# A change to a kernel

A Trainium2 kernel in raw Bass. Each change is traced through the code before it is run; then its result is given, and at the end why.

## The inputs

From the reference program:

~~~python
D_MODEL = 1024
BATCH = 1
SEQ = 256
DEPTH = 1
CHUNK = 64
SG_BLOCK = 128
A_WIDTH = 1024
A_GROUPS = 8
A_GROUP_DIM = A_WIDTH // A_GROUPS
B_WIDTH = 1024
B_GROUPS = 8
CONV_WIDTH = 3
D_FF = 4 * D_MODEL
N_BRANCHES = 2
EPS = 1e-6
IN_COLS = 2 * A_WIDTH + 3 * B_WIDTH + N_BRANCHES * D_MODEL
D_MIX = D_MODEL
D_MLSTM = D_MIX // 2
D_MOBA = D_MIX - D_MLSTM
MLSTM_HEADS = 4
MLSTM_HEAD_DIM = D_MLSTM // MLSTM_HEADS
MLSTM_CHUNK = 64
CONV_WIDTH_2 = 4
MOBA_HEADS = 8
MOBA_HEAD_DIM = D_MOBA // MOBA_HEADS
MOBA_BLOCK = 256
MOBA_TOPK = 3
MOBA_Q_CHUNK = 32
N_GROUPS = 4
EXPERTS_PER_GROUP = 8
N_EXPERTS = N_GROUPS * EXPERTS_PER_GROUP
EXPERT_TOPK = 2
D_EXPERT = 512
MOE_ROW_BLOCK = 256
IN_COLS_2 = 4 * D_MLSTM + 2 * MLSTM_HEADS + 3 * D_MOBA
_drawn_inputs = setup_inputs
def setup_inputs(seed=0):
    out = dict(first_inputs(seed))
    for name, value in second_inputs(seed + 1).items():
        if name != "x":
            out[name + "_2"] = value
    return out
def setup_inputs(seed=0):
    import zlib
    import numpy as np
    out = dict(_drawn_inputs(seed))
    spreads = {}
    factors = {'b_gate': 8.0,
     'b_ada_2': 2.906,
     'g_norm1_2': 8.0,
     'b_conv_2': 8.0,
     'g_mlstm_head_2': 8.0,
     'g_norm2_2': 5.031,
     'b_router_group_2': 8.0,
     'b_router_expert_2': 8.0,
     'g_final_2': 2.86}
    for name, (base, spread) in spreads.items():
        noise = np.random.default_rng([zlib.crc32(name.encode()), seed]).standard_normal(out[name].shape)
        drawn = base * np.exp(spread * noise) if base else spread * noise
        out[name] = __import__('jax').numpy.asarray(drawn.astype(out[name].dtype))
    for name, factor in factors.items():
        out[name] = (out[name] * factor).astype(out[name].dtype)
    return out
~~~

## The kernel

This version passes the check below. Parts that the changes do not touch are left out, as marked.

~~~python
import numpy as np
import concourse.bass as bass
from concourse import mybir
DT = mybir.dt
F32 = DT.float32
F32R = DT.float32r
I32 = DT.int32
ACT = mybir.ActivationFunctionType
ALU = mybir.AluOpType
AX = mybir.AxisListType.X
EPS = 1e-6
D = 1024
BIG = 1.0e30
FAR = 4096.0
NE = 32
SLOTS = 64
# ... lines 17 to 24 left out
VEC = {}
# ... lines 26 to 28 left out
    VEC[_n] = _at
    _at += _w
NVEC = _at
CST = {}
_at = 0
for _n, _w in WIDTHS:
    CST[_n] = _at
# ... lines 36 to 39 left out
QK, VM, OM, GT, QA, KA, VA = 0, 1024, 1536, 2048, 2056, 2568, 3080
# ... lines 41 to 53 stand in the diff
        self.nth = nth
        self.raw, self.before = raw, before
# ... lines 56 to 62 left out
class Kit:
    def __init__(self, nc, A, out):
        self.A, self.out, self.nc = A, out, nc
        self.S = Sems(nc)
        self.bank = [nc.alloc_psum_tensor(f"bank{i}", [128, 512], F32) for i in range(8)]
# ... lines 68 to 70 left out
        def slot(name, k, shape, dt=F32, off=0):
            n = int(np.prod(shape[1:])) * 4
            assert off + n <= 8192, name
            return nc.alloc_sbuf_tensor_at(name, shape, dt, offset=slots + 8192 * k + off)
# ... lines 75 to 85 left out
        self.cst = small("cst", [128, NCST])
        self.vec = small("vec", [128, NVEC])
        self.st = small("st", [128, 128])
# ... lines 89 to 91 left out
        self.ada_cols = small("ada_cols", [128, 32])
        self.a1 = small("a1", [128, 8])
        self.a2c = small("a2c", [128, 8])
# ... lines 95 to 97 left out
        self.rs = small("rs", [128, 2, 16])
        self.cnt = small("cnt", [128, 8, 32])
        self.wsl = small("wsl", [128, 4])
        self.ok = small("ok", [128, 2, NOV])
        self.ow = small("ow", [128, 2, NOV])
# ... lines 103 to 110 left out
        self.ws = slot("ws", 8, [128, 8, 128])
# ... lines 112 to 117 stand in the diff
        self.ah = slot("ah", 5, [128, 8, 256], F32R)
# ... lines 119 to 129 left out
        self.fh = slot("fh", 5, [128, 8, 256], F32R)
        self.fl = slot("fl", 6, [128, 8, 256], F32R)
# ... lines 132 to 141 left out
        self.Rb = slot("Rb", 7, [128, 256], F32, 2048)
        self.nh = slot("nh", 5, [128, 8, 256], F32R)
        self.nl = slot("nl", 6, [128, 8, 256], F32R)
        self.nf = slot("nf", 4, [128, 8, 256])
        self.qT = slot("qT", 4, [128, 8, 256])
        self.R = {n: slot(f"row_{n}", 10, [4, 256], F32, 2048 + 1024 * k) for k, n in enumerate(("i", "f", "w0", "w1"))}
# ... lines 148 to 152 left out
        self.vmt = slot("vmt", 2, [128, 2, 512])
        self.vat = slot("vat", 2, [128, 2, 512], F32, 4096)
        self.omt = slot("omt", 1, [128, 2, 512])
        self.mix = slot("mix", 10, [128, 2, 1024])
        self.junk1 = slot("junk1", 1, [128, 128], F32, 4096)
        self.ghb = slot("ghb", 1, [128, 512], F32, 4608)
        self.wr = slot("wr", 1, [128, 8, 36], F32, 6656)
        self.brb = slot("brb", 1, [128, 36], F32, 7808)
        self.SX = [slot("S0", 4, [128, 4, 384]), slot("S1", 8, [128, 4, 384])]
        self.PTt = [slot("PTt0", 3, [128, 4, 384]), slot("PTt1", 4, [128, 4, 384])]
        self.mxh = slot("mxh", 5, [128, 8, 256], F32R)
        self.mxl = slot("mxl", 6, [128, 8, 256], F32R)
# ... lines 165 to 185 left out
    def C(self, n, lo=0, hi=None, rows=slice(0, 128)):
        return self.cst[rows, CST[n] + lo:CST[n] + (CW[n] if hi is None else hi)]
    def V(self, n, k, rows=slice(0, 128)):
        return self.vec[rows, VEC[n] + k:VEC[n] + k + 1]
    def stat(self, k, n=1):
        return self.st[:, k:k + n]
    def order_weights(self):
        A, self.halves, self.of, n_ada = self.A, [], {"mm": [], "ada": []}, [0]
        self.half_of, self.in_raw = {}, {}
        def add(kind, src, chunks, info=None):
# ... lines 196 to 261 left out
    def expert_buffers(self, slot, base):
        S, n_mm = self.S, len(self.mm)
# ... lines 264 to 273 left out
        for n in range(n_mm - RING, n_mm):
            for k, side in enumerate(("whi", "wlo")):
                w = (n % RING) + RING * k
                t = self.nc.alloc_sbuf_tensor_at(f"e_{side}{n % RING}", [128, 2048], F32, offset=base + 8192 * (RAW + w))
                buffer(t, f"e_{side}{n % RING}", 0, ("used", n + 1))
        for k in (5, 6):
# ... lines 280 to 285 stand in the diff
        _, sem, before, _ = self.ebuf[i % len(self.ebuf)]
        return sem, before + 16 * (i // len(self.ebuf) + 1)
    def place_psum(self):
        S, self.at, self.before = self.S, {}, {}
        freed = [None] * 8
        def use(name, *places):
            self.at[name] = [self.bank[b] for b, _, _ in places]
            self.before[name] = [freed[b] for b, _, _ in places if freed[b] is not None]
            for b, sem, value in places:
                freed[b] = (S[sem], value)
# ... lines 296 to 352 left out
        other("fT2", "x_lo", SPLIT["f"] + 6)
        other("fT3", "x_lo", SPLIT["f"] + 8)
# ... lines 355 to 372 stand in the diff
            use(f"decay{h}", ((7, 5, 6, 4)[h], "et", 2 * h + 2))
# ... lines 374 to 431 left out
def pe_program(e, K):
    S, raw, whi, wlo, bank, C = K.S, K.raw, K.whi, K.wlo, K.bank, K.C
    def free(use):
        for sem, value in K.before[use]:
            e.wait_ge(sem, value)
    def turn(use, src, k):
        free(use)
        b = K.at[use][0]
        for c in range(2):
            for t in range(2):
                o = 256 * c + 128 * t
                m = e.transpose(b[:, o:o + 128], src[:, t, 256 * k + 128 * c:256 * k + 128 * c + 128], C("ident"))
        m.then_inc(S["turned"], 1)
# ... lines 445 to 451 stand in the diff
    def ada_rows_out(g):
        free(f"adar{g}")
        e.wait_ge(S["ada_st"], 8 * g + 8)
        e.matmul(K.at[f"adar{g}"][0][:, :], C("ones"), K.ada_acc[g % 2][:, :], start=True,
                 stop=True).then_inc(S["ada_r"], 1)
    def dense_half(n, xh, xl, hf, banks, start, stop, ready=None):
# ... lines 458 to 473 left out
    def dense(use, n, xh, xl, ready=None, mid=None):
# ... lines 475 to 479 left out
    def dense_turned(use, n, xh, xl, ready=None, mid=None):
        free(use)
        b = K.at[use]
        for hf in range(2):
            s = (n + hf) % RING
            e.wait_ge(S["hi"], n + hf + 1)
            for c in range(4):
                k = 4 * hf + c
                if ready:
                    e.wait_ge(S[ready[0]], ready[1](k))
                for q in range(4):
                    o = b[q // 2][:, 256 * (q % 2):256 * (q % 2) + 256]
                    w_h = whi[s][:, 512 * c + 128 * q:512 * c + 128 * q + 128]
                    w_l = wlo[s][:, 512 * c + 128 * q:512 * c + 128 * q + 128]
                    e.matmul(o, w_h, xh[:, k, :], start=k == 0 and q % 2 == 0, stop=False, skip_group_check=True)
                    e.matmul(o, w_h, xl[:, k, :], start=False, stop=False, skip_group_check=True)
                    if c == 0 and q == 0:
                        e.wait_ge(S["lo"], n + hf + 1)
                    m = e.matmul(o, w_l, xh[:, k, :], start=False, stop=k == 7, skip_group_check=True)
            m.then_inc(S["used"], 1)
            if hf == 0 and mid:
                mid()
# ... lines 502 to 508 left out
    dense("U1", 6, K.hh, K.hl)
# ... lines 510 to 516 stand in the diff
            for g in range(4):
# ... lines 518 to 560 left out
    def turn_f(q):
        e.wait_ge(S["x"], X_AT["1"] + 2 * q + 2)
        for k in (2 * q, 2 * q + 1):
# ... lines 564 to 575 stand in the diff
        for c in range(2):
            f = 2 * hf + c
# ... lines 578 to 614 stand in the diff
    for c in range(8):
        for n, (a_, r_) in enumerate(((K.gwh, K.nh), (K.gwh, K.nl), (K.gwl, K.nh))):
            m = e.matmul(K.at["gates"][0][:, 0:256], a_[:, c, :], r_[:, c, :], start=c == 0 and n == 0,
# ... lines 618 to 632 stand in the diff
        e.matmul(K.at[f"decay{h}"][0][:, 0:256],
                 K.cst[0:4, CST["ident"] + h:CST["ident"] + h + 1].to_broadcast([4, 128]), K.R["M"][:, :], start=True,
                 stop=True).then_inc(S["dec_mm"], 1)
# ... lines 636 to 668 left out
# ... lines 669 to 676 stand in the diff
        m.then_inc(S["shift_mm"], 1)
    dense("OM", 84, K.nh, K.nl, mid=last_scores)
# ... lines 679 to 696 left out
    for t in range(2):
        free(f"ml{t}")
        b, dn = K.at[f"ml{t}"]
        for h in range(4):
            for s_ in range(t + 1):
                e.matmul(b[:, 128 * h:128 * h + 128], K.ET[:, h, s_, 128 * t:128 * t + 128],
                         K.vmt[:, s_, 128 * h:128 * h + 128], start=s_ == 0, stop=s_ == t)
            for s_ in range(t + 1):
# ... lines 705 to 725 stand in the diff
# ... lines 726 to 750 left out
    def keep_x(t, q):
# ... lines 752 to 761 stand in the diff
# ... lines 762 to 766 left out
# ... lines 767 to 788 stand in the diff
# ... lines 789 to 888 left out
# ... lines 889 to 895 stand in the diff
    def hi(n):
        h = K.mm[n]
        e.wait_ge(S[f"raw{h.raw}"], h.loaded)
        if n >= RING:
            e.wait_ge(S["used"], n - RING + 1)
        e.activation(whi[n % RING][:, :], raw[h.raw][:, :], ACT.Copy).then_inc(S["hi"], 1)
# ... lines 902 to 905 left out
    def root(nth, k, w=2):
# ... lines 907 to 924 stand in the diff
        e.wait_ge(S["turned"], TURNED["x"] + k + 1)
        for c in range(2):
            e.activation(K.hh[:, 2 * k + c, :], K.at[f"xT{k}"][0][:, 256 * c:256 * c + 256], ACT.Copy,
                         scale=V("g_mix", 2 * k + c)).then_inc(S["x_hi"], 1)
# ... lines 929 to 936 left out
    def leave(use, p, dst, o, fn, done, scaled=True):
        e.wait_ge(S["used"], 2 * p + 2)
        for t in range(2):
            d = dst[:, t, o:o + 512]
            if scaled:
                e.activation(d, K.at[use][t][:, :], fn, scale=stat(t)).then_inc(S[done], 1)
            else:
                e.activation(d, K.at[use][t][:, :], fn).then_inc(S[done], 1)
# ... lines 945 to 1058 left out
    for g in range(8):
# ... lines 1060 to 1070 stand in the diff
        for k in range(2):
            e.activation(K.zz[g % 2][:, 2 * k:2 * k + 2, :], two(K.at[f"ff{g}"][k]), ACT.Relu).then_inc(S["relu"], 1)
# ... lines 1073 to 1080 left out
    for t in range(2):
        for n in range(2):
# ... lines 1083 to 1085 left out
            squares(K.x[:, t, 512 * n:512 * n + 512], 24 + 4 * n + t, K.junk9[:, 512:1024])
# ... lines 1087 to 1104 stand in the diff
    def leave_turned(use, n, dst, g, done):
        e.wait_ge(S["used"], n)
# ... lines 1107 to 1112 left out
    R = K.R
# ... lines 1114 to 1144 left out
    for o in range(2):
        e.wait_ge(S["conv"], CONV["2"] + 24)
# ... lines 1147 to 1165 stand in the diff
            e.activation(K.PTt[half][:, hq, :], K.at[f"pt{half}{hq}"][0][:, 0:384], ACT.Copy).then_inc(S["pt_a"], 1)
# ... lines 1167 to 1171 left out
    hi(88)
# ... lines 1173 to 1178 stand in the diff
        for h in range(4):
            i = 4 * t + h
            e.wait_ge(S["mnum"], i + 1)
            if i:
# ... lines 1183 to 1191 stand in the diff
            e.wait_ge(S["sq"], 25 + g)
# ... lines 1193 to 1212 left out
    rs = K.rs
# ... lines 1214 to 1287 left out
def dve_program(e, K):
    S, raw, whi, wlo, bank, C, V, stat = K.S, K.raw, K.whi, K.wlo, K.bank, K.C, K.V, K.stat
    A_SUM = [0]
    def ada_half():
# ... lines 1292 to 1294 left out
        if A_SUM[0] == 0:
# ... lines 1296 to 1302 stand in the diff
            e.scalar_tensor_tensor(out=acc[:, :], in0=raw[h.raw][:, 512 * c:512 * c + 512],
                                   scalar=K.sc[:, 4 * k + c:4 * k + c + 1], in1=acc[:, :], op0=ALU.mult,
                                   op1=ALU.add).then_inc(S["ada_st"], 1)
        A_SUM[0] += 1
    def lo(n):
        h = K.mm[n]
        while A_SUM[0] < len(K.of["ada"]) and K.of["ada"][A_SUM[0]].i < h.i:
            ada_half()
        e.wait_ge(S["hi"], n + 1)
        e.tensor_tensor(wlo[n % RING][:, :], raw[h.raw][:, :], whi[n % RING][:, :].bitcast(F32),
                        ALU.subtract).then_inc(S["lo"], 1)
    def two(b):
        return b[:, :].rearrange("p (c t) -> p c t", c=2)
    def inv_rms(nth, k, n, w=2):
        e.tensor_scalar(stat(k, w), stat(k, w), 1.0 / n, EPS, ALU.mult, ALU.add).then_inc(S["ms"], 1)
        e.wait_ge(S["sd"], nth)
        e.reciprocal(stat(k, w), stat(k, w)).then_inc(S["rs"], 1)
# ... lines 1320 to 1336 left out
    lo(6)
# ... lines 1338 to 1344 stand in the diff
    lo(7)
# ... lines 1346 to 1403 left out
        e.tensor_tensor(K.cl[:, o, :], K.y[:, o, :], K.ch[:, o, :].bitcast(F32), ALU.subtract).then_inc(S["x_lo"], 1)
# ... lines 1405 to 1473 left out
    e.tensor_tensor(stat(16, 2), stat(16, 2), stat(18, 2), ALU.add).then_inc(S["st"], 1)
# ... lines 1475 to 1481 stand in the diff
        o, i_ = slice(32 * k, 32 * k + 4), slice(4 * k, 4 * k + 4)
        e.tensor_copy(K.gwh[:, :, o], K.gw[:, :, i_]).then_inc(S["gw_s"], 1)
        e.wait_ge(S["gw_s"], 2 * k + 1)
        e.tensor_tensor(K.gwl[:, :, o], K.gw[:, :, i_], K.gwh[:, :, o].bitcast(F32), ALU.subtract).then_inc(S["gw_s"], 1)
    lo(43)
    for g in range(8):
# ... lines 1488 to 1495 left out
        for k in range(2):
            o = slice(2 * k, 2 * k + 2)
            e.wait_ge(S["zh"], 2 * g + k + 1)
            e.tensor_tensor(K.zl[g % 2][:, o, :], z_[:, o, :], K.zh[g % 2][:, o, :].bitcast(F32),
                            ALU.subtract).then_inc(S["zl"], 1)
        lo(n + 4)
# ... lines 1502 to 1525 stand in the diff
            e.tensor_tensor(K.xg[:, t, o], K.x[:, t, o], K.nfb[:, o], ALU.mult).then_inc(S["xg"], 1)
# ... lines 1527 to 1558 stand in the diff
    lo(76)
    R = K.R
# ... lines 1561 to 1565 left out
    e.tensor_scalar(R["w0"][:, :], R["f"][:, :], -1.0, None, ALU.mult).then_inc(S["gd"], 1)
    e.wait_ge(S["gd"], 1)
    e.tensor_tensor(R["w0"][:, :], R["w0"][:, :], R["f"][:, :], ALU.min).then_inc(S["gd"], 1)
    e.wait_ge(S["g_act"], 1)
    e.tensor_scalar(R["w0"][:, :], R["w0"][:, :], 1.0, None, ALU.add).then_inc(S["gd"], 1)
# ... lines 1571 to 1575 left out
    e.tensor_tensor_scan(R["F"][:, :], R["f"][:, :], R["w1"][:, :], 0.0, ALU.add, ALU.add).then_inc(S["F"], 1)
# ... lines 1577 to 1581 left out
    e.tensor_tensor(R["w0"][:, :], R["F"][:, :], R["M"][:, :], ALU.add).then_inc(S["gd"], 1)
    lo(77)
    lo(78)
    def conv2(c0):
        for c in range(c0, c0 + 4):
            e.wait_ge(S["conv0"], CONV0["2"] + c + 1)
            for n, (k, d) in enumerate(((2, 1), (1, 2), (0, 3))):
                if n:
                    e.wait_ge(S["conv"], CONV["2"] + 3 * c + n)
# ... lines 1591 to 1602 stand in the diff
# ... lines 1603 to 1617 left out
    for half in range(2):
        Sx, k = K.SX[half], 72 + 28 * half
# ... lines 1620 to 1623 left out
        for q in range(2):
            e.wait_ge(S["S_a"], 2 * half + q + 1)
            e.tensor_tensor(Sx[:, 2 * q:2 * q + 2, 256:384],
                            b[1 + q][:, :].rearrange("p (h s) -> p h s", h=2)[:, :, 128:256],
                            pen.broadcast_to([128, 2, 128]), ALU.add).then_inc(S["S_d"], 1)
        e.wait_ge(S["S_d"], 3 * half + 3)
        e.tensor_reduce(stat(k, 4), Sx[:, :, 0:128], AX, ALU.max, negate=False).then_inc(S["mx"], 1)
# ... lines 1631 to 1638 stand in the diff
        for s_ in range(2):
# ... lines 1640 to 1645 stand in the diff
            e.wait_ge(S["pt_mm"], 4 * half + hq + 1)
# ... lines 1647 to 1650 left out
# ... lines 1651 to 1657 stand in the diff
    for half in range(2):
        k = 72 + 28 * half
        e.wait_ge(S["out_mm"], OUT["v"] + half + 1)
        e.wait_ge(S["rcp"], half + 1)
        for t in range(2):
            e.tensor_tensor(K.mix[:, t, 512:1024].rearrange("p (h w d) -> p w h d", h=4, w=2)[:, half, :, :],
# ... lines 1664 to 1671 stand in the diff
        e.wait_ge(S["x_hi"], SPLIT["mx"] + n)
        e.tensor_tensor(K.mxl[:, 2 * k:2 * k + 2, :], two(K.at[f"mxT{k}"][0]),
                        K.mxh[:, 2 * k:2 * k + 2, :].bitcast(F32), ALU.subtract).then_inc(S["x_lo"], 1)
# ... lines 1675 to 1681 stand in the diff
# ... lines 1682 to 1696 left out
        e.wait_ge(S["rs"], 6 + t)
        e.wait_ge(S["og"], t + 1)
        for h in range(4):
# ... lines 1700 to 1714 stand in the diff
# ... lines 1715 to 1736 left out
    lg, rs = K.lg, K.rs
    WT, MK, RK, T0, T1, T2 = (K.tab[:, k, :, :] for k in range(6))
# ... lines 1739 to 1773 left out
    def weigh(part):
# ... lines 1775 to 1779 left out
        else:
# ... lines 1781 to 1785 left out
            step(e.tensor_tensor(WT, WT, wide(rs[:, :, 9:10], 32), ALU.mult))
# ... lines 1787 to 1792 stand in the diff
        n_cn[0] += 1
        ins.then_inc(S["cn"], 1)
        e.wait_ge(S["cn"], n_cn[0])
# ... lines 1796 to 1819 left out
    def blocks(base, n, rank):
# ... lines 1821 to 1871 left out
# ... lines 1872 to 1898 stand in the diff
# ... lines 1899 to 1912 left out
                                   in1=K.gfb[:, o], op0=ALU.mult, op1=ALU.mult).then_inc(S["fin"], 1)
# ... lines 1914 to 1925 stand in the diff
    e.wait_ge(S["raw1"], 16)
# ... lines 1927 to 1933 stand in the diff
    e.dma_start(K.nfb[:, :], A["norm_final_g"].broadcast_to([128, 1024])).then_inc(S["l_nfb"], 16)
# ... lines 1935 to 1939 left out
    e.wait_ge(S["used"], 36)
    e.memset(K.gwh[:, :, :].bitcast(F32), 0.0).then_inc(S["gw_z"], 1)
    e.memset(K.gwl[:, :, :].bitcast(F32), 0.0).then_inc(S["gw_z"], 1)
# ... lines 1943 to 1953 stand in the diff
    S, A = K.S, K.A
# ... lines 1955 to 1962 left out
    def load_expert(i, src):
# ... lines 1964 to 1969 left out
        sem, _ = K.loaded(i)
# ... lines 1971 to 1997 left out
    K = Kit(nc, A, out)
# ... lines 1999 to 2043 left out
    A = {k: nc.dram_tensor(f"in_{k}", a.shape, F32, kind="ExternalInput").ap() for k, a in arrays.items()}
# ... lines 2045 to 2051 left out
    A, out = make(nc, arrays)
# ... lines 2053 to 2055 left out
~~~

## The check

Each version is built for the chip and then run in the instruction-level simulator with its race detector on. The run must end, and the outputs must be finite and agree with the reference within bounds. A version can fail by a data race, a semaphore race, a deadlock, NaN or inf, wrong values, a read of memory that it has not written, or a refusal by the build. The simulator fills memory that was never written with NaN and refuses most reads of bytes that still belong to an earlier tile.

## Change 1, to the kernel above

~~~diff
--- before.py
+++ after.py
@@ -41,13 +41,14 @@
 TURNED = {"x": 0, "a": 4, "z": 8, "b": 12, "m": 16, "f": 20, "x2": 24, "mix": 28, "x3": 32}
 SPLIT = {"h": 0, "a": 8, "c": 12, "m": 16, "f": 20, "n": 28, "mx": 36}
 X_AT = {"1": 0, "2": 4, "3": 8, "4": 12}
-ST_AT = {"1": 0, "2": 1, "4": 5}
+ST_AT = {"1": 0, "2": 2}
+COUNTED = 25
 ROUTE = {"rank": 1, "over": 2}
 CONV0 = {"1": 0, "2": 8}
 CONV = {"1": 0, "2": 16}
 MIX = {"s": 0, "m": 2}
 OUT = {"v": 0, "m": 2}
-ROWS = {4: 1, 5: 2, 10: 3, 11: 4}
+ROWS = {4: 1, 5: 2}
 class Half:
     def __init__(self, i, kind, src, chunks, info, nth, raw, before):
         self.i, self.kind, self.src, self.chunks, self.info = i, kind, src, chunks, info
@@ -112,6 +113,8 @@
         self.gvb = slot("gvb", 8, [128, 1024], F32, 4096)
         self.bgb = slot("bgb", 9, [128, 2048])
         self.ada_acc = [slot(f"ada_acc{k}", 10, [128, 512], F32, 2048 * k) for k in range(2)]
+        self.ada_acc += [slot(f"ada_acc{k}", 9, [128, 512], F32, 2048 * (k % 2)) for k in (2, 3)]
+        self.ada_acc += [slot(f"ada_acc{k}", 7, [128, 512], F32, 4096 + 2048 * (k % 2)) for k in (4, 5)]
         self.nfb = slot("nfb", 10, [128, 1024], F32, 4096)
         self.gate1b = slot("gate1b", 11, [128, 1024])
         self.gate2q = slot("gate2q", 11, [128, 512], F32, 4096)
@@ -280,6 +283,8 @@
             buffer(slot(f"es{k}", k, [128, 2048]), f"es{k}", 0, ("used", n_mm))
         buffer(slot("es8", 8, [128, 2048]), "es8", 0, ("route_mm", 1))
         buffer(slot("es0", 0, [128, 2048]), "es0", 0, ("kept", 1), ("tl", 2))
+    def acc(self, g):
+        return self.ada_acc[g - 4 if 6 <= g < 10 else g % 2]
     def weights(self, i):
         return self.ebuf[i % len(self.ebuf)][0]
     def loaded(self, i):
@@ -355,18 +360,14 @@
         use("ffo", *[(4 + k, "x", X_AT["2"] + k + 1) for k in range(4)])
         for g in range(8):
             pair(f"ff{g}", g, "relu", 2 * g + 2)
-            free_pair = 2 * ((g + 1) % 2)
-            if 0 < g < 7:
-                if g < 5:
-                    use(f"adac{g + 5}", (free_pair, "ada_cols", g + 4))
-                else:
-                    use(f"adar{g + 5}", (free_pair, "ada_rows", ROWS[g + 5]))
+        use("adac6", (4, "ada_cols", 5))
         for k in range(4):
             use(f"x2T{k}", (k, "nf", 2 * k + 2))
-        use("Rb", (4, "Rb", 1))
-        use("QK0", (5, "qT", 1), (6, "qT", 2))
+        use("adar10", (5, "ada_rows", 3))
+        use("Rb", (7, "Rb", 1))
+        use("QK0", (6, "qT", 1), (0, "qT", 2))
         use("gates", (7, "gate", 2))
-        use("QK1", (0, "qT", 3), (1, "qT", 4))
+        use("QK1", (1, "qT", 3), (5, "qT", 4))
         use("QA", (2, "qaT", 1), (3, "qaT", 2))
         use("decay", (4, "col", 2))
         for h in range(4):
@@ -445,7 +446,7 @@
     def ada_cols_out(g):
         free(f"adac{g}")
         e.wait_ge(S["ada_st"], 8 * g + 8)
-        b, acc = K.at[f"adac{g}"][0], K.ada_acc[g % 2]
+        b, acc = K.at[f"adac{g}"][0], K.acc(g)
         for c in range(4):
             m = e.matmul(b[:, c:c + 1], acc[:, 128 * c:128 * c + 128], C("ones", 0, 1), start=True, stop=True)
         m.then_inc(S["ada_c"], 1)
@@ -510,7 +511,7 @@
     def mix_a(t):
         e.wait_ge(S["vn"], 2)
         e.wait_ge(S["ws_z"], 1)
-        e.wait_ge(S["l_ws"], 32)
+        e.wait_ge(S["l_ws"], 48)
         for q in range(2):
             free(f"mixa{t}{q}")
             b = K.at[f"mixa{t}{q}"][0]
@@ -564,12 +565,7 @@
             turn(f"fT{k}", K.x, k)
     dense("wo0", 36, K.mh, K.ml, ("x_lo", lambda k: SPLIT["m"] + k // 2 + 1), last_m)
     dense("wo1", 38, K.mh, K.ml, mid=lambda: turn_f(0))
-    def ada_pair(g):
-        if g < 10:
-            ada_cols_out(g)
-        else:
-            ada_rows_out(g)
-    def ff2_half(p, hf, n, ts):
+    def ff2_half(p, hf, n, ts, qs=(0, 1)):
         s = n % RING
         b = K.at["ffo"]
         e.wait_ge(S["hi"], n + 1)
@@ -578,37 +574,66 @@
             for t in ts:
                 for which, lhs in ((0, K.zh), (1, K.zl)):
                     a = lhs[p % 2][:, f, 128 * t:128 * t + 128]
-                    for q in range(2):
+                    for q in qs:
                         o = b[2 * t + q][:, :]
                         r = slice(1024 * c + 512 * q, 1024 * c + 512 * q + 512)
                         m = e.matmul(o, a, whi[s][:, r], start=p == 0 and f == 0 and which == 0,
                                      stop=p == 7 and f == 3 and which == 1)
                         if which == 0:
-                            if c == 0 and q == 0:
+                            if c == 0 and q == qs[0]:
                                 e.wait_ge(S["lo"], n + 1)
                             m = e.matmul(o, a, wlo[s][:, r], start=False, stop=False)
         return m
     dense_turned("ff0", 40, K.fh, K.fl, ("x_lo", lambda k: SPLIT["f"] + k + 1), lambda: turn_f(1))
     for g in range(1, 8):
-        dense_turned(f"ff{g}", 38 + 4 * g, K.fh, K.fl, None, (lambda g=g: ada_pair(g + 5)) if g < 7 else None)
+        dense_turned(f"ff{g}", 38 + 4 * g, K.fh, K.fl, None)
         if g == 1:
             free("ffo")
         e.wait_ge(S["zl"], 2 * g)
         ff2_half(g - 1, 0, 40 + 4 * g, (0, 1)).then_inc(S["used"], 1)
         ff2_half(g - 1, 1, 41 + 4 * g, (0, 1)).then_inc(S["used"], 1)
     e.wait_ge(S["zl"], 16)
-    ff2_half(7, 0, 70, (0,))
-    ff2_half(7, 1, 71, (0,)).then_inc(S["ff2_t0"], 1)
-    ff2_half(7, 0, 70, (1,)).then_inc(S["used"], 1)
-    ff2_half(7, 1, 71, (1,)).then_inc(S["used"], 1)
+    for t in range(2):
+        for q in range(2):
+            m0 = ff2_half(7, 0, 70, (t,), (q,))
+            m1 = ff2_half(7, 1, 71, (t,), (q,))
+            if t and q:
+                m0.then_inc(S["used"], 1)
+                m1.then_inc(S["used"], 1)
+            else:
+                m1.then_inc(S["ff2"], 1)
+    def last_cols():
+        free("adac6")
+        e.wait_ge(S["ada_st"], 8 * 9 + 8)
+        for g in range(6, 10):
+            for c in range(4):
+                k = 4 * (g - 6) + c
+                m = e.matmul(K.at["adac6"][0][:, k:k + 1], K.acc(g)[:, 128 * c:128 * c + 128], C("ones", 0, 1),
+                             start=True, stop=True)
+        m.then_inc(S["ada_c"], 1)
+    def last_rows():
+        free("adar10")
+        e.wait_ge(S["ada_st"], 8 * 11 + 8)
+        for k in range(2):
+            m = e.matmul(K.at["adar10"][0][64 * k:64 * k + 64, :], C("ones", 0, 64), K.acc(10 + k)[:, :], start=True,
+                         stop=True)
+        m.then_inc(S["ada_r"], 1)
+    def stay_busy(n, use, w=512):
+        free(use)
+        for _ in range(n):
+            e.matmul(K.at[use][0][:, 0:w], C("ident"), K.cst[:, 0:w], start=True, stop=True)
+    last_cols()
     e.wait_ge(S["x"], X_AT["2"] + 4)
     for k in range(4):
         turn(f"x2T{k}", K.x, k)
+    last_rows()
+    stay_busy(1, "Rb")
     free("Rb")
     e.wait_ge(S["diag"], 2)
     for t in range(2):
         m = e.matmul(K.at["Rb"][0][:, 128 * t:128 * t + 128], C("ones"), K.diag[:, t, :], start=True, stop=True)
     m.then_inc(S["gates_mm"], 1)
+    stay_busy(2, "QK0")
     dense_turned("QK0", 72, K.nh, K.nl, ("x_lo", lambda k: SPLIT["n"] + k + 1))
     free("gates")
     e.wait_ge(S["gw_s"], 4)
@@ -618,15 +643,16 @@
                          stop=c == 7 and n == 2)
     m.then_inc(S["gates_mm"], 1)
     dense_turned("QK1", 74, K.nh, K.nl)
-    dense_turned("QA", 76, K.nh, K.nl)
-    b = K.at["decay"][0]
-    free("decay")
-    for k, (row, sem, value) in enumerate((("i", "F", 2), ("w0", "E", 1))):
-        e.wait_ge(S[sem], value)
-        for t in range(2):
-            m = e.transpose(b[:, 8 * k + 4 * t:8 * k + 4 * t + 4], K.R[row][:, 128 * t:128 * t + 128],
-                            K.cst[0:4, CST["ident"]:CST["ident"] + 4])
-    m.then_inc(S["dec_mm"], 1)
+    def turn_decay():
+        b = K.at["decay"][0]
+        free("decay")
+        for k, (row, sem, value) in enumerate((("i", "F", 2), ("w0", "E", 1))):
+            e.wait_ge(S[sem], value)
+            for t in range(2):
+                m = e.transpose(b[:, 8 * k + 4 * t:8 * k + 4 * t + 4], K.R[row][:, 128 * t:128 * t + 128],
+                                K.cst[0:4, CST["ident"]:CST["ident"] + 4])
+        m.then_inc(S["dec_mm"], 1)
+    dense_turned("QA", 76, K.nh, K.nl, None, turn_decay)
     e.wait_ge(S["F"], 3)
     for h in range(4):
         free(f"decay{h}")
@@ -669,8 +695,8 @@
     def last_scores():
         att_turn(1)
         free("shift")
-        e.wait_ge(S["l_wr"], 32)
-        e.wait_ge(S["ada_cols"], 6)
+        e.wait_ge(S["l_late"], 80)
+        e.wait_ge(S["ada_cols"], 5)
         for c in range(8):
             m = e.matmul(K.at["shift"][0][:, 0:36], K.ada_cols[:, 16 + c:17 + c].to_broadcast([128, 128]),
                          K.wr[:, c, :], start=c == 0, stop=c == 7)
@@ -705,21 +731,28 @@
                 m = e.matmul(dn[:, h:h + 1], K.ET[:, h, s_, 128 * t:128 * t + 128], C("ones", 0, 1), start=s_ == 0,
                              stop=s_ == t)
         m.then_inc(S["out_mm"], 1)
-    e.wait_ge(S["att"], 4)
-    turn("mxT2", K.mix, 2)
-    turn("mxT3", K.mix, 3)
+        if t == 0:
+            e.wait_ge(S["att"], 4)
+            turn("mxT2", K.mix, 2)
+            turn("mxT3", K.mix, 3)
+    def turn_h(t):
+        free(f"mxT{t}")
+        e.wait_ge(S["hm"], 4 * t + 4)
+        for c in range(4):
+            m = e.transpose(K.at[f"mxT{t}"][0][:, 128 * c:128 * c + 128], K.mix[:, t, 128 * c:128 * c + 128], C("ident"))
+        m.then_inc(S["turned"], 1)
     for g in range(2):
+        if g:
+            turn_h(0)
         free(f"wo2_{g}")
         dense_half(86 + g, K.mxh, K.mxl, 1, K.at[f"wo2_{g}"], True, False, ("x_lo", lambda k: SPLIT["mx"] + k // 2 - 1))
-    e.wait_ge(S["hm"], 8)
-    turn("mxT0", K.mix, 0)
-    turn("mxT1", K.mix, 1)
+    turn_h(1)
     def last(t, g, chunks=range(4)):
         n = 88 + g
         s, o = n % RING, K.at[f"wo2_{g}"][t][:, :]
         e.wait_ge(S["hi"], n + 1)
         for c in chunks:
-            e.wait_ge(S["x_lo"], SPLIT["mx"] + c // 2 + 3)
+            e.wait_ge(S["x_lo"], SPLIT["mx"] + t + 3)
             a_h, a_l = K.mxh[:, c, 128 * t:128 * t + 128], K.mxl[:, c, 128 * t:128 * t + 128]
             r_h, r_l = whi[s][:, 512 * c:512 * c + 512], wlo[s][:, 512 * c:512 * c + 512]
             e.matmul(o, a_h, r_h, start=False, stop=False)
@@ -752,10 +785,6 @@
         free(f"moe{2 * t + q}")
         return e.matmul(K.at[f"moe{2 * t + q}"][0][:, :], C("ident"), K.x[:, t, 512 * q:512 * q + 512], start=True,
                         stop=False, skip_group_check=True)
-    def stay_busy(n, w=512):
-        free("warm")
-        for _ in range(n):
-            e.matmul(K.at["warm"][0][:, 0:w], C("ident"), K.cst[:, 0:w], start=True, stop=True)
     last(0, 0)
     last(0, 1)
     last(1, 0)
@@ -767,22 +796,22 @@
     route(0, 1)
     last(1, 1, (2, 3))
     route(1, 0)
-    stay_busy(1)
+    stay_busy(1, "warm")
     turn_x(1, 1)
-    stay_busy(1, 256)
+    stay_busy(1, "warm", 256)
     route(1, 1)
     keep_x(0, 0)
     keep_x(0, 1)
     keep_x(1, 0)
     keep_x(1, 1).then_inc(S["kept"], 1)
-    stay_busy(3)
+    stay_busy(3, "warm")
     MK = K.tab[:, 1, :, :]
     free("rank")
     e.wait_ge(S["rt"], 20)
     b = K.at["rank"][0]
     e.matmul(b[:, 0:64], C("lt"), MK.rearrange("p t n -> p (t n)"), start=True, stop=False, skip_group_check=True)
     e.matmul(b[:, 32:64], C("ones"), MK[:, 0, :], start=False, stop=True, skip_group_check=True).then_inc(S["route_mm"], 1)
-    stay_busy(2)
+    stay_busy(2, "warm")
     def blocks(base, n, weight):
         def gather(p, q):
             free(f"gat{p}_{q}")
@@ -889,7 +918,7 @@
     e.wait_ge(S["ovf"], 1)
     count = e.value_load(K.ovf[0:1, 0:1], min_val=0, max_val=NOV - 1)
     with e.If(count > 0):
-        e.wait_ge(S["oc"], 89)
+        e.wait_ge(S["cn"], COUNTED + 89)
         blocks(NE, NOV, lambda t, j: K.ow[:, t, j:j + 1])
 def act_program(e, K):
     S, raw, whi, bank, V, stat = K.S, K.raw, K.whi, K.bank, K.V, K.stat
@@ -907,18 +936,19 @@
         e.wait_ge(S["ms"], nth)
         e.activation(stat(k, w), stat(k, w), ACT.Sqrt).then_inc(S["sd"], 1)
     def ada_cols_in(g):
-        o = 4 * g if g < 4 else 4 * g - 8
-        e.wait_ge(S["ada_c"], g + 1 if g < 4 else g - 1)
-        e.activation(K.ada_cols[:, o:o + 4], K.at[f"adac{g}"][0][:, 0:4], ACT.Copy).then_inc(S["ada_cols"], 1)
+        n = 4 if g < 4 else 16
+        e.wait_ge(S["ada_c"], min(g, 4) + 1)
+        e.activation(K.ada_cols[:, 4 * min(g, 4):4 * min(g, 4) + n], K.at[f"adac{g}"][0][:, 0:n],
+                     ACT.Copy).then_inc(S["ada_cols"], 1)
     def ada_rows_in(g):
-        e.wait_ge(S["ada_r"], ROWS[g])
-        k = g % 2
         if g < 10:
+            k = g % 2
+            e.wait_ge(S["ada_r"], ROWS[g])
             e.activation(K.gate1b[:, 512 * k:512 * k + 512], K.at[f"adar{g}"][0][:, :],
                          ACT.Copy).then_inc(S["ada_rows"], 1)
         else:
-            r = slice(64 * k, 64 * k + 64)
-            e.activation(K.gate2q[r, :], K.at[f"adar{g}"][0][r, :], ACT.Copy).then_inc(S["ada_rows"], 1)
+            e.wait_ge(S["ada_r"], 3)
+            e.activation(K.gate2q[:, :], K.at["adar10"][0][:, :], ACT.Copy).then_inc(S["ada_rows"], 1)
     e.wait_ge(S["l_vec"], 16)
     e.activation(K.sc[:, :], K.vec[:, VEC["c"]:VEC["c"] + 8], ACT.Silu).then_inc(S["silu_c"], 1)
     for k in range(4):
@@ -1060,11 +1090,6 @@
         n = 38 + 4 * g if g else 40
         if g:
             hi(n + 3)
-            if g < 7:
-                if g < 5:
-                    ada_cols_in(g + 5)
-                else:
-                    ada_rows_in(g + 5)
         e.wait_ge(S["used"], n + 2)
         if g > 1:
             e.wait_ge(S["zl"], 2 * g - 2)
@@ -1087,18 +1112,20 @@
             e.wait_ge(S["xg"], i + 1)
             e.wait_ge(S["sq"], 9 + 2 * i)
             squares(K.xg[:, t, 512 * n:512 * n + 512], 26 + 4 * n + t, K.junk9[:, 0:512])
-    root(4, 24)
-    root(5, 26)
+    root(4, 28)
     e.wait_ge(S["gates_mm"], 1)
     e.activation(K.Rb[:, :], K.at["Rb"][0][:, 0:256], ACT.Copy).then_inc(S["Rb"], 1)
     e.wait_ge(S["ada_cols"], 2)
     for q in range(8):
         e.wait_ge(S["nf"], q + 1)
         e.activation(K.nh[:, q, :], K.nf[:, q, :], ACT.Identity, bias=K.ada_cols[:, q:q + 1]).then_inc(S["x_hi"], 1)
+    ada_cols_in(6)
     hi(73)
+    ada_rows_in(10)
     hi(74)
+    root(5, 24)
     e.wait_ge(S["turned"], TURNED["x2"] + 4)
-    e.wait_ge(S["rs"], 4)
+    e.wait_ge(S["rs"], 5)
     for t in range(2):
         e.activation(K.x[:, t, :], K.xg[:, t, :], ACT.Copy, scale=stat(24 + t)).then_inc(S["xn"], 1)
     hi(75)
@@ -1147,19 +1174,21 @@
         d = K.qc[:, 4 * o:4 * o + 4, :]
         e.activation(d, d, ACT.Silu).then_inc(S["qc"], 1)
     for half in range(2):
-        Sx, k = K.SX[half], 72 + 28 * half
+        Sx = K.SX[half]
         e.wait_ge(S["mix_mm"], MIX["s"] + half + 1)
         for q in range(2):
             e.activation(Sx[:, 2 * q:2 * q + 2, 128:256],
                          K.at[f"att{half}"][1 + q][:, :].rearrange("p (h s) -> p h s", h=2)[:, :, 0:128],
                          ACT.Copy).then_inc(S["S_a"], 1)
+    for half in range(2):
+        Sx, k = K.SX[half], 72 + 28 * half
         e.wait_ge(S["mx"], 3 * half + 3)
         for hq in range(4):
             for t, o in ((0, slice(0, 128)), (1, slice(128, 384))):
                 e.activation(Sx[:, hq, o], Sx[:, hq, o], ACT.Exp, bias=stat(k + 4 * t + hq), scale=ASC,
                              accum_out=stat(k + 8 + 4 * t + hq)).then_inc(S["exp"], 1)
+    leave("VM", 41, K.vmt, 0, ACT.Copy, "vmt", False)
     hi(85)
-    leave("VM", 41, K.vmt, 0, ACT.Copy, "vmt", False)
     def probs_turned(half):
         for hq in (1, 3):
             e.wait_ge(S["pt_mm"], 4 * half + hq + 1)
@@ -1173,6 +1202,10 @@
     def mix_hi(k, n):
         e.wait_ge(S["turned"], TURNED["mix"] + n)
         e.activation(K.mxh[:, 2 * k:2 * k + 2, :], two(K.at[f"mxT{k}"][0]), ACT.Copy).then_inc(S["x_hi"], 1)
+    def head_hi(t):
+        e.wait_ge(S["turned"], TURNED["mix"] + 3 + t)
+        e.activation(K.mxh[:, 0:4, 128 * t:128 * t + 128],
+                     K.at[f"mxT{t}"][0][:, :].rearrange("p (c s) -> p c s", c=4), ACT.Copy).then_inc(S["x_hi"], 1)
     mix_hi(2, 1)
     mix_hi(3, 2)
     for t in range(2):
@@ -1183,9 +1216,10 @@
                 e.wait_ge(S["sq"], 16 + i)
             squares(K.mix[:, t, 128 * h:128 * h + 128], 44 + 16 * t + h, K.junk1[:, :])
         root(6 + t, 44 + 16 * t, 4)
-    mix_hi(0, 3)
-    mix_hi(1, 4)
-    hi(89)
+        if t == 0:
+            hi(89)
+            head_hi(0)
+    head_hi(1)
     def x3_squares(t, g):
         e.wait_ge(S["x"], X_AT["3"] + 2 * t + g + 1)
         if t:
@@ -1296,7 +1330,7 @@
             e.wait_ge(S["silu_c"], 1)
         if k == 0:
             e.wait_ge(S[f"l_bada{g % 2}"], 16 * (g // 2) + 16)
-        acc = K.ada_acc[g % 2]
+        acc = K.acc(g)
         for c in range(4):
             if k or c:
                 e.wait_ge(S["ada_st"], 4 * A_SUM[0] + c)
@@ -1338,7 +1372,7 @@
     e.wait_ge(S["sq"], 4)
     inv_rms(2, 8, D)
     e.wait_ge(S["rs"], 2)
-    e.wait_ge(S["l_gvb"], 16)
+    e.wait_ge(S["l_ws"], 48)
     for t in range(2):
         e.scalar_tensor_tensor(out=K.vt[:, t, :], in0=K.vt[:, t, :], scalar=stat(8 + t), in1=K.gvb[:, :], op0=ALU.mult,
                                op1=ALU.mult).then_inc(S["vn"], 1)
@@ -1475,7 +1509,7 @@
     e.wait_ge(S["st"], ST_AT["1"] + 1)
     inv_rms(3, 16, D)
     e.wait_ge(S["rs"], 3)
-    e.tensor_tensor(stat(16, 2), stat(16, 2), stat(16, 2), ALU.mult).then_inc(S["r2"], 1)
+    e.tensor_tensor(stat(16, 2), stat(16, 2), stat(16, 2), ALU.mult).then_inc(S["st"], 1)
     e.wait_ge(S["l_gw"], 16)
     e.wait_ge(S["gw_z"], 2)
     for k in range(2):
@@ -1502,24 +1536,21 @@
         if g:
             lo(n + 5)
             lo(n + 6)
-    e.wait_ge(S["ada_rows"], 4)
-    e.wait_ge(S["ada_cols"], 8)
+    e.wait_ge(S["ada_cols"], 4)
     e.scalar_tensor_tensor(out=K.a1[:, :], in0=K.ada_cols[:, 8:16], scalar=1.0, in1=K.vec[:, VEC["g1"]:VEC["g1"] + 8],
                            op0=ALU.add, op1=ALU.mult).then_inc(S["a1"], 1)
     e.wait_ge(S["a1"], 1)
     e.tensor_tensor(K.a1[:, :], K.a1[:, :], K.vec[:, VEC["g_nf"]:VEC["g_nf"] + 8], ALU.mult).then_inc(S["a1"], 1)
-    e.scalar_tensor_tensor(out=K.a2c[:, :], in0=K.ada_cols[:, 24:32], scalar=1.0, in1=K.vec[:, VEC["g2"]:VEC["g2"] + 8],
-                           op0=ALU.add, op1=ALU.mult).then_inc(S["a2c"], 1)
-    e.wait_ge(S["r2"], 1)
+    e.wait_ge(S["st"], ST_AT["1"] + 2)
     e.wait_ge(S["l_nfb"], 16)
     e.wait_ge(S["zl"], 16)
     for t in range(2):
-        if t == 0:
-            e.wait_ge(S["ff2_t0"], 1)
-        else:
-            e.wait_ge(S["used"], 72)
         for n in range(2):
             o, i = slice(512 * n, 512 * n + 512), 2 * t + n
+            if i < 3:
+                e.wait_ge(S["ff2"], i + 1)
+            else:
+                e.wait_ge(S["used"], 72)
             e.scalar_tensor_tensor(out=K.x[:, t, o], in0=K.at["ffo"][i][:, :], scalar=stat(16 + t), in1=K.x[:, t, o],
                                    op0=ALU.mult, op1=ALU.add).then_inc(S["x"], 1)
             e.wait_ge(S["x"], X_AT["2"] + i + 1)
@@ -1527,32 +1558,33 @@
     e.wait_ge(S["sq"], 16)
     e.tensor_tensor(stat(24, 4), stat(24, 4), stat(28, 4), ALU.add).then_inc(S["st"], 1)
     e.wait_ge(S["st"], ST_AT["2"] + 1)
-    inv_rms(4, 24, D)
+    e.scalar_tensor_tensor(out=stat(28, 2), in0=stat(24, 2), scalar=EPS, in1=stat(26, 2), op0=ALU.mult,
+                           op1=ALU.add).then_inc(S["st"], 1)
+    e.wait_ge(S["st"], ST_AT["2"] + 2)
+    e.tensor_scalar(stat(28, 2), stat(28, 2), 1.0 / D, EPS * EPS, ALU.mult, ALU.add).then_inc(S["ms"], 1)
+    e.wait_ge(S["sd"], 4)
+    e.reciprocal(stat(28, 2), stat(28, 2)).then_inc(S["rs"], 1)
     e.wait_ge(S["rs"], 4)
-    e.tensor_tensor(stat(28, 2), stat(24, 2), stat(24, 2), ALU.mult).then_inc(S["st"], 1)
-    e.wait_ge(S["st"], ST_AT["2"] + 2)
-    e.tensor_tensor(stat(26, 2), stat(26, 2), stat(28, 2), ALU.mult).then_inc(S["st"], 1)
-    e.wait_ge(S["st"], ST_AT["2"] + 3)
-    inv_rms(5, 26, D)
-    e.wait_ge(S["rs"], 5)
-    e.tensor_tensor(stat(28, 2), stat(24, 2), stat(26, 2), ALU.mult).then_inc(S["st"], 1)
-    e.wait_ge(S["st"], ST_AT["2"] + 4)
     for t in range(2):
         e.tensor_scalar(K.diag[:, t, :], C("ident"), stat(28 + t), None, ALU.mult).then_inc(S["diag"], 1)
     e.wait_ge(S["a1"], 2)
     e.wait_ge(S["Rb"], 1)
-    for k in range(4):
+    def nf_out(k):
         e.wait_ge(S["turned"], TURNED["x2"] + k + 1)
         for q in (2 * k, 2 * k + 1):
             e.scalar_tensor_tensor(out=K.nf[:, q, :], in0=K.at[f"x2T{k}"][0][:, 256 * (q % 2):256 * (q % 2) + 256],
                                    scalar=K.a1[:, q:q + 1], in1=K.Rb[:, :], op0=ALU.mult,
                                    op1=ALU.mult).then_inc(S["nf"], 1)
-        if k % 2:
-            for q in range(2 * k - 2, 2 * k + 2):
-                e.wait_ge(S["x_hi"], SPLIT["n"] + q + 1)
-                e.scalar_tensor_tensor(out=K.nl[:, q, :], in0=K.nf[:, q, :], scalar=K.ada_cols[:, q:q + 1],
-                                       in1=K.nh[:, q, :].bitcast(F32), op0=ALU.add,
-                                       op1=ALU.subtract).then_inc(S["x_lo"], 1)
+    nf_out(0)
+    for k in range(4):
+        if k < 3:
+            nf_out(k + 1)
+        for q in (2 * k, 2 * k + 1):
+            e.wait_ge(S["x_hi"], SPLIT["n"] + q + 1)
+            e.scalar_tensor_tensor(out=K.nl[:, q, :], in0=K.nf[:, q, :], scalar=K.ada_cols[:, q:q + 1],
+                                   in1=K.nh[:, q, :].bitcast(F32), op0=ALU.add,
+                                   op1=ALU.subtract).then_inc(S["x_lo"], 1)
+    inv_rms(5, 24, D)
     lo(73)
     lo(74)
     lo(75)
@@ -1591,12 +1623,12 @@
                 e.scalar_tensor_tensor(out=K.qc[:, c, d:256], in0=K.qT[:, c, 0:256 - d], scalar=V("conv2", 8 * k + c),
                                        in1=K.qc[:, c, d:256], op0=ALU.mult, op1=ALU.add).then_inc(S["conv"], 1)
     conv2(0)
-    lo(79)
-    lo(80)
     e.wait_ge(S["dec_mm"], 1)
     b = K.at["decay"][0]
     e.tensor_copy(K.acol[:, :, :], b[:, 0:8].rearrange("p (t h) -> p t h", t=2)).then_inc(S["col"], 1)
     e.tensor_copy(K.ecol[:, :, :], b[:, 8:16].rearrange("p (t h) -> p t h", t=2)).then_inc(S["col"], 1)
+    lo(79)
+    lo(80)
     e.wait_ge(S["col"], 2)
     for h in range(4):
         e.wait_ge(S["dec_mm"], h + 2)
@@ -1631,8 +1663,6 @@
         e.tensor_reduce(stat(k + 4, 4), Sx[:, :, 128:384], AX, ALU.max, negate=False).then_inc(S["mx"], 1)
         e.wait_ge(S["mx"], 3 * half + 2)
         e.tensor_scalar(stat(k, 8), stat(k, 8), -ASC, None, ALU.mult).then_inc(S["mx"], 1)
-        e.wait_ge(S["exp"], 8 * half + 8)
-        e.reciprocal(stat(k + 16, 8), stat(k + 8, 8)).then_inc(S["rcp"], 1)
     e.wait_ge(S["et_e"], 2)
     for h in range(4):
         e.wait_ge(S["mix_mm"], MIX["m"] + h + 1)
@@ -1640,6 +1670,10 @@
             d = K.ET[:, h, s_, 128 * s_:256]
             e.scalar_tensor_tensor(out=d, in0=K.at[f"msc{h}"][0][:, 384 * s_:256 + 256 * s_], scalar=MSC, in1=d,
                                    op0=ALU.mult, op1=ALU.mult).then_inc(S["sc"], 1)
+    for half in range(2):
+        k = 72 + 28 * half
+        e.wait_ge(S["exp"], 8 * half + 8)
+        e.reciprocal(stat(k + 16, 8), stat(k + 8, 8)).then_inc(S["rcp"], 1)
     lo(85)
     def probs_turned(half):
         for hq in (0, 2):
@@ -1651,7 +1685,7 @@
     lo(86)
     probs_turned(1)
     e.wait_ge(S["shift_mm"], 1)
-    e.wait_ge(S["l_br"], 32)
+    e.wait_ge(S["l_late"], 80)
     e.tensor_tensor(K.brb[:, :], K.brb[:, :], K.at["shift"][0][:, 0:36], ALU.add).then_inc(S["br"], 1)
     lo(87)
     lo(88)
@@ -1664,8 +1698,11 @@
                             K.at[f"av{half}"][0][:, 256 * t:256 * t + 256].rearrange("p (h d) -> p h d", h=4),
                             stat(k + 16 + 4 * t, 4).unsqueeze(2).broadcast_to([128, 4, 64]),
                             ALU.mult).then_inc(S["att"], 1)
+    e.wait_ge(S["ada_cols"], 5)
+    e.scalar_tensor_tensor(out=K.a2c[:, :], in0=K.ada_cols[:, 24:32], scalar=1.0, in1=K.vec[:, VEC["g2"]:VEC["g2"] + 8],
+                           op0=ALU.add, op1=ALU.mult).then_inc(S["a2c"], 1)
     e.wait_ge(S["a2c"], 1)
-    e.wait_ge(S["l_wr"], 32)
+    e.wait_ge(S["l_late"], 80)
     e.tensor_tensor(K.wrs[:, :, :], K.wr[:, :, :], K.a2c[:, :].unsqueeze(2).broadcast_to([128, 8, 36]),
                     ALU.mult).then_inc(S["wrs"], 1)
     def mix_lo(k, n):
@@ -1675,7 +1712,7 @@
     mix_lo(2, 1)
     mix_lo(3, 2)
     e.wait_ge(S["omt"], 2)
-    e.wait_ge(S["l_ghb"], 16)
+    e.wait_ge(S["l_late"], 80)
     for t in range(2):
         k = 40 + 16 * t
         b, dn = K.at[f"ml{t}"]
@@ -1700,15 +1737,21 @@
             o = slice(128 * h, 128 * h + 128)
             e.scalar_tensor_tensor(out=K.mix[:, t, o], in0=K.mix[:, t, o], scalar=stat(k + 4 + h), in1=K.omt[:, t, o],
                                    op0=ALU.mult, op1=ALU.mult).then_inc(S["hm"], 1)
-    mix_lo(0, 3)
-    mix_lo(1, 4)
+    def head_lo(t):
+        e.wait_ge(S["x_hi"], SPLIT["mx"] + 3 + t)
+        e.tensor_tensor(K.mxl[:, 0:4, 128 * t:128 * t + 128],
+                        K.at[f"mxT{t}"][0][:, :].rearrange("p (c s) -> p c s", c=4),
+                        K.mxh[:, 0:4, 128 * t:128 * t + 128].bitcast(F32), ALU.subtract).then_inc(S["x_lo"], 1)
+    head_lo(0)
     lo(89)
+    head_lo(1)
     def x3_out(t, g):
         if t:
             e.wait_ge(S["used"], 89 + g)
         else:
             e.wait_ge(S["wo2"], g + 1)
         e.wait_ge(S["xn"], 2)
+        e.wait_ge(S["ada_rows"], 2)
         o, i = slice(512 * g, 512 * g + 512), 2 * t + g + 1
         e.tensor_tensor(K.gx[:, t, o], K.at[f"wo2_{g}"][t][:, :], K.gate1b[:, o], ALU.mult).then_inc(S["gx"], 1)
         e.wait_ge(S["gx"], i)
@@ -1787,6 +1830,7 @@
             step(e.tensor_tensor(T2, T2, wide(rs[:, :, 8:9], 32), ALU.mult))
             step(e.tensor_tensor(WT, WT, T2, ALU.add))
     e.memset(stat(32, 2), 1.0).then_inc(S["warm"], 1)
+    e.wait_ge(S["ada_rows"], 3)
     cnt = K.cnt
     n_cn = [0]
     def counted(ins):
@@ -1872,27 +1916,23 @@
         return count
     count = blocks(0, NE, RK)
     with e.If(count > 0):
-        n_oc = [0]
-        def listed(ins):
-            n_oc[0] += 1
-            ins.then_inc(S["oc"], 1)
-            e.wait_ge(S["oc"], n_oc[0])
+        assert n_cn[0] == COUNTED
         ok, ow = K.ok, K.ow
         kb = cnt[:, 4, :].unsqueeze(1).broadcast_to([128, 2, 32])
         hot = cnt[:, 5, :].unsqueeze(1).broadcast_to([128, 2, 32])
-        listed(e.scalar_tensor_tensor(out=T0, in0=kb, scalar=float(SLOTS), in1=RK, op0=ALU.mult, op1=ALU.add))
+        counted(e.scalar_tensor_tensor(out=T0, in0=kb, scalar=float(SLOTS), in1=RK, op0=ALU.mult, op1=ALU.add))
         for j in range(NOV):
-            listed(e.tensor_scalar(cnt[:, 5, :], cnt[:, 4, :], float(j), None, ALU.is_le))
-            listed(e.tensor_scalar(cnt[:, 6, :], cnt[:, 3, :], float(j), None, ALU.is_gt))
-            listed(e.tensor_tensor(cnt[:, 5, :], cnt[:, 5, :], cnt[:, 6, :], ALU.mult))
-            listed(e.tensor_tensor(T1, T0, hot, ALU.mult))
-            listed(e.tensor_reduce(ok[:, :, j:j + 1], T1, AX, ALU.add))
-            listed(e.tensor_scalar(ok[:, :, j:j + 1], ok[:, :, j:j + 1], float(-SLOTS * (j + 1)), None, ALU.add))
-            listed(e.tensor_reduce(cnt[:, 7, 16:17], cnt[:, 5, :], AX, ALU.add))
-            listed(e.tensor_scalar(cnt[:, 7, 17:18], cnt[:, 7, 16:17], -FAR, FAR, ALU.mult, ALU.add))
-            listed(e.tensor_scalar(ok[:, :, j:j + 1], ok[:, :, j:j + 1], cnt[:, 7, 17:18], None, ALU.add))
-            listed(e.tensor_tensor(T1, WT, hot, ALU.mult))
-            listed(e.tensor_reduce(ow[:, :, j:j + 1], T1, AX, ALU.add))
+            counted(e.tensor_scalar(cnt[:, 5, :], cnt[:, 4, :], float(j), None, ALU.is_le))
+            counted(e.tensor_scalar(cnt[:, 6, :], cnt[:, 3, :], float(j), None, ALU.is_gt))
+            counted(e.tensor_tensor(cnt[:, 5, :], cnt[:, 5, :], cnt[:, 6, :], ALU.mult))
+            counted(e.tensor_tensor(T1, T0, hot, ALU.mult))
+            counted(e.tensor_reduce(ok[:, :, j:j + 1], T1, AX, ALU.add))
+            counted(e.tensor_scalar(ok[:, :, j:j + 1], ok[:, :, j:j + 1], float(-SLOTS * (j + 1)), None, ALU.add))
+            counted(e.tensor_reduce(cnt[:, 7, 16:17], cnt[:, 5, :], AX, ALU.add))
+            counted(e.tensor_scalar(cnt[:, 7, 17:18], cnt[:, 7, 16:17], -FAR, FAR, ALU.mult, ALU.add))
+            counted(e.tensor_scalar(ok[:, :, j:j + 1], ok[:, :, j:j + 1], cnt[:, 7, 17:18], None, ALU.add))
+            counted(e.tensor_tensor(T1, WT, hot, ALU.mult))
+            counted(e.tensor_reduce(ow[:, :, j:j + 1], T1, AX, ALU.add))
         blocks(NE, NOV, ok)
         e.wait_ge(S["comb"], NE + NOV)
     e.wait_ge(S["comb_t0"], NE)
@@ -1914,12 +1954,17 @@
 def pool_program(e, K):
     S, A = K.S, K.A
     def ada_start(g):
-        acc = K.ada_acc[g % 2]
-        if g > 1:
-            if g - 2 in ROWS:
-                e.wait_ge(S["ada_r"], ROWS[g - 2])
-            else:
-                e.wait_ge(S["ada_c"], g - 1 if g < 6 else g - 3)
+        acc = K.acc(g)
+        if g in (10, 11):
+            e.wait_ge(S["ada_r"], ROWS[g - 6])
+        elif g in (8, 9):
+            e.wait_ge(S["m"], 4)
+        elif g in (6, 7):
+            e.wait_ge(S["gr"], 8)
+        elif g > 1:
+            e.wait_ge(S["ada_c"], g - 1)
+        if g > 7:
+            e.wait_ge(S["ada_st"], 8 * (g - 2) + 8)
         e.memset(acc[:, :], 0.0).then_inc(S["ada_z"], 1)
         e.wait_ge(S["ada_z"], g + 1)
         e.dma_start(acc[0:1, :], A["b_ada_2"][0:1, 512 * g:512 * g + 512]).then_inc(S[f"l_bada{g % 2}"], 16)
@@ -1927,7 +1972,7 @@
     e.dma_start(K.ws[0:64, :, :], A["w_sT"][0:64]).then_inc(S["l_ws"], 16)
     e.dma_start(K.ws[64:128, :, 64:128], A["w_sT"][64:128, :, 64:128]).then_inc(S["l_ws"], 16)
     e.wait_ge(S["raw2"], 16)
-    e.dma_start(K.gvb[:, :], A["norm_v_g"].broadcast_to([128, 1024])).then_inc(S["l_gvb"], 16)
+    e.dma_start(K.gvb[:, :], A["norm_v_g"].broadcast_to([128, 1024])).then_inc(S["l_ws"], 16)
     e.wait_ge(S["raw4"], 16)
     e.dma_start(K.bgb[:, :], A["b_gate"].broadcast_to([128, 2048])).then_inc(S["l_bgb"], 16)
     e.wait_ge(S["raw5"], 16)
@@ -1943,11 +1988,11 @@
     for g in range(7, 12):
         ada_start(g)
     e.wait_ge(S["used"], 72)
-    e.dma_start(K.ghb[:, :], A["g_mlstm_head_2"].broadcast_to([128, 512])).then_inc(S["l_ghb"], 16)
-    e.dma_start(K.wr[:, :, 0:4], A["w_router_group_2"][0].rearrange("(c p) n -> p c n", p=128)).then_inc(S["l_wr"], 16)
-    e.dma_start(K.wr[:, :, 4:36], A["w_router_expert_2"][0].rearrange("(c p) n -> p c n", p=128)).then_inc(S["l_wr"], 16)
-    e.dma_start(K.brb[:, 0:4], A["b_router_group_2"].broadcast_to([128, 4])).then_inc(S["l_br"], 16)
-    e.dma_start(K.brb[:, 4:36], A["b_router_expert_2"].broadcast_to([128, 32])).then_inc(S["l_br"], 16)
+    e.dma_start(K.ghb[:, :], A["g_mlstm_head_2"].broadcast_to([128, 512])).then_inc(S["l_late"], 16)
+    e.dma_start(K.wr[:, :, 0:4], A["w_router_group_2"][0].rearrange("(c p) n -> p c n", p=128)).then_inc(S["l_late"], 16)
+    e.dma_start(K.wr[:, :, 4:36], A["w_router_expert_2"][0].rearrange("(c p) n -> p c n", p=128)).then_inc(S["l_late"], 16)
+    e.dma_start(K.brb[:, 0:4], A["b_router_group_2"].broadcast_to([128, 4])).then_inc(S["l_late"], 16)
+    e.dma_start(K.brb[:, 4:36], A["b_router_expert_2"].broadcast_to([128, 32])).then_inc(S["l_late"], 16)
     e.wait_ge(S["route_mm"], 1)
     e.dma_start(K.gfb[:, :], A["g_final_2"].broadcast_to([128, 1024])).then_inc(S["l_gfb"], 16)
 def sp_program(e, K):
~~~

### Trace

1. Hunks in order.
 - Constants: `ST_AT`, `COUNTED = 25`, `ROWS` cut to groups 4 and 5.
 - `ada_acc` gains four tiles: slot 9 at bytes 0 and 2048, slot 7 at 4096 and 6144. `acc(g)` indexes them.
 - `place_psum`: adac6 on bank 4, adar10 on bank 5, Rb on 7, QK0 on 6 and 0, QK1 on 1 and 5.
 - PE: `l_ws` 48; `ff2_half` takes `qs`; `last_cols`, `last_rows`, `stay_busy`; decay turns inside QA; mix turns moved; head turns per token tile.
 - ACT: column and row copies moved, `root(4, 28)`, `root(5, 24)`, exps after both score copies, `head_hi`.
 - DVE: fused norm, `nf_out`, `a2c` later, reciprocals later, `head_lo`, `counted` for `listed`.
 - Pool: waits of `ada_start`; DMAs merged onto `l_ws` and `l_late`.

2. Accumulator index. `g - 4 if 6 <= g < 10 else g % 2` gives 6→2, 7→3, 8→4, 9→5, 10→0, 11→1. The tiles end at 4096 of slot 9 and 8192 of slot 7. `Rb` occupies 2048 to 3072 of slot 7, so it is clear. `bgb` fills slot 9, and groups 6 and 7 wait `gr` >= 8. Groups 8 and 9 wait `m` >= 4. Producers of `gr` and `m`, and junk9's offset, stand in lines left out.

3. Does reuse of `acc` 0 and 1 by groups 10 and 11 lose group 4 or 5? `ada_r` >= `ROWS[4]` = 1 and `ROWS[5]` = 2 follow the row matmuls of those groups. Row "i" at slot 10 bytes 2048 to 3072 overlaps acc 1, but its gate result comes from a PE group issued after `last_rows`. The Trainium skill states MATMULs start and complete in program order. Closed.

4. Can DMAs of two groups mix on `l_bada`? For g=8 the pool waits `ada_st` >= 56, which is group 6 summed; g=11 waits 80, which is group 9. Groups 6 and 7 take no such wait: order against groups 4 and 5 must come through `gr` 8 and `used` 36. The placement of ada halves is in lines left out, so this remains a risk without a printed failure.

5. Column path. `last_cols` waits `ada_st` 80, writes columns 0 to 15 of bank 4, and raises `ada_c` from 4 to 5. ACT waits `min(6, 4) + 1` = 5 and copies 16 columns to `ada_cols` 16 to 31, the same places as before. `a1` reads 8:16 after `ada_cols` 4; shift and `a2c` wait for 5. Closed.

6. Row path. `last_rows` writes partitions 0-63 and 64-127 of bank 5 with 64-column ones; both are legal column positions. `ada_r` reaches 3, ACT copies the whole tile, and DVE waits `ada_rows` 3 before the tail and 2 before `gate1b`. The halves for group 11 were previously summed by ff6, so waiting for 96 here closes no cycle.

7. Banks. adac6 waits `x` 5 on bank 4; adar10 `x` 6 on 5; QK0 `x` 7 on 6 and `nf` 2 on 0; Rb `x` 8 on 7. `stay_busy(2, "QK0")` waits `nf` 2, which needs `Rb`, raised from `gates_mm` 1, issued earlier. Decay on bank 4 waits `ada_cols` 5. No cycle.

8. ff2 tail. (t,q) = (0,0), (0,1), (1,0) raise `ff2` to 1, 2, 3; (1,1) raises `used` to 71 and 72. Weight 70's last reader is the `m0` of (1,1). `start` is only at p=0, and stop comes at f=3 in every bank. DVE waits `ff2` i+1 for i<3, then `used` 72. Closed.

9. Norm values. With s the first sum and q the second, the old product is 1/sqrt((s/D+eps)(q r²/D+eps)), which equals 1/sqrt((q+eps s)/D+eps²). The new code forms exactly that in stat 28. `st` runs 1, then 2 for the square, 3 for the sum and 4 for the fused term; `ST_AT["2"]` = 2 agrees. `sd` 4 is root 4. `root(5, 24)` waits `ms` 5, issued after all `nl`; ACT precedes it with hi(74), whose ring slot is freed without lo(73) if the ring has at least three places.

10. `nf_out(k+1)` before `nl` of k: at k=0 DVE writes nf 0..3, then nl 0,1 behind `x_hi` 29, 30; at k=3 it does only nl 6,7. The total of eight increments each is kept.

11. Decay inside QA: it waits `F` 2 and `E` 1 after `used` 77. DVE's printed row work precedes lo(77), and its `dec_mm` wait sits before lo(79), not before QA's own lo. ACT's line for `E` is left out.

12. Attention. ACT copies both halves' scores before either exp, so the scores of half 1 must not follow the turn of half 0 on PE. Those PE lines are left out; `MIX` counts both score groups first. Reciprocals still wait `exp` 8 and 16 and precede the `rcp` wait.

13. Head. `turn_h(0)` waits `hm` 4, `turned` becomes 31, `head_hi(0)` gives `x_hi` +3, `head_lo(0)` gives `x_lo` +3, and `last` waits `t + 3`. For t=1 the values are 8, 32, +4, +4. ACT now waits `turned` 31 before the squares and root(7). If DVE emitted both inv_rms calls before the first `hm`, that would lock; the lines just before `e.wait_ge(S["rs"], 6 + t)` are not printed. The printed body waits `6 + t` per tile, which fits a per-tile order.

14. Merged counts. `l_ws`: three DMAs, 48, and both printed waits are for the full total. `l_late`: five DMAs, 80, all waits 80. The overflow list has 1 + 11·8 = 89 steps if `NOV` is 8, matching the old 89, and `COUNTED` is asserted at build.

15. Forecast: every printed count and bank order closes. The riskiest new access is the memset of the slot 9 and slot 7 accumulators, closed by `gr` 8 and `m` 4 so far as the lines show. A remaining lock in the head path or a mix on `l_bada` is possible but not shown. A pass is expected.

Verdict before the run: it passes the check (chance of passing: 70 in 100).

### Result

The version failed with a semaphore race.

~~~text
SemaphoreRace: DVE (I-3352) waits for semaphore $225 l_bada0 >= 48, which can be met by Pool (I-3036) (incremented it to 48) and also by Pool (I-3044) (incremented it to 64): on hardware the wait may pass after either.
~~~

## Trying a fix

Step 4 left this open. DVE's wait for `l_bada0` >= 48 is group 4's; Pool's increment to 64 is group 6's DMA, unordered behind `gr` alone. Group 6 needs the `ada_st` wait that `if g > 7` gives only later groups; the patch gives it to group 7 too.

~~~diff
--- before.py
+++ after.py
@@ -1964,5 +1964,5 @@
         elif g > 1:
             e.wait_ge(S["ada_c"], g - 1)
-        if g > 7:
+        if g > 5:
             e.wait_ge(S["ada_st"], 8 * (g - 2) + 8)
         e.memset(acc[:, :], 0.0).then_inc(S["ada_z"], 1)
~~~

Group 6 now waits for `ada_st` 40 and group 7 for 48. Those sums come after DVE's waits on `l_bada0` and `l_bada1`, so the next increments are ordered behind them. No new lock is expected: the old waits for `ada_r` 1 and 2 at these calls already implied both counts. A second fault in the moved head, bank or accumulator code may have been hidden by this one. Chance of passing: 72 in 100.

The patched version passed the check.

The run confirms that the added wait cures the race and that no further fault stops this version in the simulator; it was not run on a chip. It does not test any other hunk alone. Only the bias load needs the order, but the wait stands before `e.memset(acc[:, :], 0.0)`, so group 6 cannot clear its tile before group 4's sums end, nor group 7 before group 5's. The report names group 6 alone: the printed call for group 7 stands behind the wait for `used` 36, and whether that wait already gave its load the order rests on lines left out.

## Why change 1 failed

On a semaphore raised by loads of 16 each, as `l_bada0` is, an increment that a wait does not count must be ordered after that wait or after the increments it counts. Before the change, PE's `ada_st` wait ahead of `ada_r` 1 and 2 gave that order. The Trainium skill, "DMA: Bandwidth & Descriptors", says a later DMA's early engine completions can fill a shared count. On a chip, group 4's bias row could thus be summed before it lands.

The trace in hindsight. Step 4 asked the right question and left it open: "order against groups 4 and 5 must come through `gr` 8 and `used` 36". It looked for that order in waits whose link to the sums of groups 4 and 5 was not printed. For group 6, `used` 36 could not serve at all: the calls after that wait start with `for g in range(7, 12):`, so the call for group 6 stands before it. Step 15 then said that "every printed count and bank order closes", which is false: the order of the loads on `l_bada0` did not close. The `gr` 8 that it cites for the memset answers at most for the bytes of the tile.

The printed diff held the evidence. The removed branch `if g - 2 in ROWS:` tied group 6 to `ada_r` 1, hence to `ada_st` 40. Following that removed wait back to DVE's wait on the bias load would have shown the lost order.

Step 13 raised a possible lock around `turn_h(0)`. The patched version keeps that code and its run ended, so no such lock occurred there.

To carry over. When a change alters the waits before loads that share a DMA semaphore, for example by giving them more buffers, check for each load that it is still ordered after the consumer's wait for the previous count on that semaphore, or after the increments which that wait counts. A wait that frees the buffer's bytes does not by itself give that order.
